# A change to a kernel

A Trainium2 kernel in Tile. Each change is traced through the code before it is run; then its result is given, and at the end why.

## The inputs

From the reference program:

~~~python
D_MODEL = 1024
BATCH = 1
SEQ = 1024
DEPTH = 1
CHUNK = 64
Q_BLOCK = 128
D_A = D_MODEL // 2
HEAD_A = 64
H_A = D_A // HEAD_A
DECAY_RANK = 64
AAA_RANK = 64
D_B = D_MODEL // 2
HEAD_B = 64
H_B = D_B // HEAD_B
RWKV_COLS = 4 * D_A + DECAY_RANK + AAA_RANK
FOX_COLS = 4 * D_B + H_B
GATE_COLS = 2 * D_MODEL
IN_COLS = RWKV_COLS + FOX_COLS + GATE_COLS
RMS_EPS = 1e-6
LNX_EPS = 64e-5
kernel_name = 'hybrid_rwkv7_fox_gated_block'
_first_inputs = setup_inputs
_narrow_inputs = setup_inputs
~~~

The reference program's inputs, by name, type and shape:

~~~text
x: float32 [1, 1024, 1024]
norm_g: float32 [1, 1024]
w_in: float32 [1, 1024, 6280]
shift_mu: float32 [1, 2176]
w_lora_up: float32 [1, 64, 512]
w0: float32 [1, 512]
a_lora_up: float32 [1, 64, 512]
a0: float32 [1, 512]
k_k: float32 [1, 512]
k_a: float32 [1, 512]
r_k: float32 [1, 8, 64]
lnx_w: float32 [1, 512]
lnx_b: float32 [1, 512]
f_bias: float32 [1, 8]
q_norm_g: float32 [1, 64]
k_norm_g: float32 [1, 64]
w_out_a: float32 [1, 512, 1024]
w_out_b: float32 [1, 512, 1024]
w_out: float32 [1, 1024, 1024]
final_norm_g: float32 [1024]
~~~

## The kernel

This version passes the check below. Parts that the changes do not touch are left out, as marked.

~~~python
# ... lines 1 to 5 stand in the diff
from concourse._compat import with_exitstack
from concourse.masks import make_identity
F32 = mybir.dt.float32
F32R = mybir.dt.float32r
I32 = mybir.dt.int32
AF = mybir.ActivationFunctionType
ALU = mybir.AluOpType
AX = mybir.AxisListType
PSUM = bass.MemoryType.PSUM
P = 128
S = 1024
D = 1024
KD = D // P
DA = 512
NP = DA // P
C = 64
NCH = S // C
HALF = 512
RMS_EPS = 1e-6
LNX_EPS = 64e-5
KAPPA = math.exp(-0.5)
COL_WD = 1536
COL_RGATE = 1664
COL_FQ = 2176
COL_FK = COL_FQ + 512
COL_FV = COL_FQ + 1024
COL_FGATE = COL_FQ + 1536
# ... lines 33 to 45 stand in the diff
    nc.vector.tensor_scalar(
        y.bitcast(I32), t.bitcast(I32), -1.0, float(0x5F3759DF), op0=ALU.mult, op1=ALU.add
    )
    for _ in range(3):
        nc.vector.tensor_mul(t, y, y)
        nc.vector.scalar_tensor_tensor(t, t, -0.5, x, op0=ALU.mult, op1=ALU.mult)
        nc.vector.scalar_tensor_tensor(y, t, 1.5, y, op0=ALU.add, op1=ALU.mult)
@with_exitstack
def kernel_body(
    ctx: ExitStack,
    tc: tile.TileContext,
    x, norm_g, w_in, shift_mu, w_lora_up, w0, a_lora_up, a0, k_k, k_a, r_k,
    lnx_w, lnx_b, f_bias, q_norm_g, k_norm_g, w_out_a, w_out_b, w_out, final_norm_g,
    out,
):
    nc = tc.nc
    x2 = x[0]
    w_in2 = w_in[0]
    cpool = ctx.enter_context(tc.tile_pool(name="cpool", bufs=1))
    wpool = ctx.enter_context(tc.tile_pool(name="wpool", bufs=2))
# ... lines 66 to 78 stand in the diff
    def add_rows(name, src):
        nonlocal n_rows
        n = src.shape[0]
        off[name] = n_rows
        nc.scalar.dma_start(rows[n_rows : n_rows + n, : src.shape[1]], src)
        n_rows += n
    def by128(v):
        return v.rearrange("(a b) -> a b", b=P)
    add_rows("g", by128(norm_g[0]))
    add_rows("mu", by128(shift_mu[0]))
    add_rows("w0", by128(w0[0]))
    add_rows("a0", by128(a0[0]))
    add_rows("kk", by128(k_k[0]))
    add_rows("ka", by128(k_a[0]))
    add_rows("lnb", by128(lnx_b[0]))
    add_rows("rk", r_k[0].rearrange("(a b) c -> a (b c)", b=2))
    for name, g in (("qg", q_norm_g), ("kg", k_norm_g)):
        off[name] = n_rows
        for h in range(2):
            nc.scalar.dma_start(rows[n_rows : n_rows + 1, 64 * h : 64 * h + 64], g)
        n_rows += 1
    col = cpool.tile([P, P], F32, tag="col", name="col")
# ... lines 101 to 118 stand in the diff
    derive("hw0", cs("w0", 0, 4), 0.5, 0.0, 4)
    derive("ha0", cs("a0", 0, 4), 0.5, 0.0, 4)
    derive("nkk", cs("kk", 0, 4), -1.0, 0.0, 4)
    derive("hkk", cs("kk", 0, 4), 0.5, 0.0, 4)
    derive("hka", cs("ka", 0, 4), 0.5, 0.0, 4)
    derive("oka", cs("ka", 0, 4), -0.5, 1.0, 4)
    gqk = cpool.tile([P, 1], F32, tag="gqk", name="gqk")
    nc.vector.scalar_tensor_tensor(gqk, cs("qg"), 0.125, cs("kg"), op0=ALU.mult, op1=ALU.mult)
    hctx = ctx.enter_context(ExitStack())
    hpool = hctx.enter_context(tc.tile_pool(name="hpool", bufs=1, side="right"))
    hTH = hpool.tile([P, KD, S], F32R, tag="hTH", name="hTH")
    hTL = hpool.tile([P, KD, S], F32R, tag="hTL", name="hTL")
    with tc.tile_pool(name="xpool", bufs=2) as xpool:
        for n in range(2):
            xts, dgs = [], []
            for j in range(4):
                t0 = n * HALF + j * P
# ... lines 136 to 141 left out
                nc.vector.tensor_scalar(
                    ss[:, 1:2], ss[:, 0:1], 1.0 / D, RMS_EPS, op0=ALU.mult, op1=ALU.add
                )
                rsqrt_newton(nc, ss[:, 2:3], ss[:, 1:2], ss[:, 3:4])
                dg = xpool.tile([P, P], F32, tag="dg", name=f"dg{n}_{j}", bufs=8)
                nc.vector.tensor_scalar(dg, ident, ss[:, 2:3], None, op0=ALU.mult)
                xts.append(xt)
                dgs.append(dg)
            for k in range(KD):
                ph = ps_pj(f"ph{n}_{k}")
                for j in range(4):
                    nc.tensor.matmul(
                        ph[:, j * P : (j + 1) * P], xts[j][:, k * P : (k + 1) * P], dgs[j],
                        start=True, stop=True,
                    )
                hs = slice(n * HALF, (n + 1) * HALF)
                nc.scalar.activation(hTH[:, k, hs], ph, AF.Copy, scale=cs("g", k))
# ... lines 159 to 169 stand in the diff
    def project(ps, wH, wL, rH, rL, n, nk=KD):
        ts_ = slice(n * HALF, (n + 1) * HALF)
        for k in range(nk):
            nc.tensor.matmul(ps, wH[:, k, :], rH[:, k, ts_], start=(k == 0), stop=False)
            nc.tensor.matmul(ps, wH[:, k, :], rL[:, k, ts_], start=False, stop=False)
            nc.tensor.matmul(ps, wL[:, k, :], rH[:, k, ts_], start=False, stop=(k == nk - 1))
    yab = dp.tile([8, P, S], F32, tag="yab", name="yab", bufs=1)
    gab = dp.tile([24, P, S], F32, tag="gab", name="gab", bufs=1)
# ... lines 178 to 192 stand in the diff
                o[:, 1:], ps[:, : HALF - 1], mu, t1[:, 1:], op0=ALU.mult, op1=ALU.add
# ... lines 194 to 200 stand in the diff
    zcol = cpool.tile([P, 1], F32, tag="zcol", name="zcol")
    nc.vector.memset(zcol, 0.0)
    ones2 = cpool.tile([P, 2], F32, tag="ones2", name="ones2")
    nc.vector.memset(ones2, 0.0)
    nc.vector.memset(ones2[0:64, 0:1], 1.0)
    nc.vector.memset(ones2[64:128, 1:2], 1.0)
    def gate_tile(j):
        def new(n):
            return opool.tile([P, HALF], F32, tag="gt", name=f"gt{j}_{n}", bufs=1)
        def store(n, t):
# ... lines 211 to 226 stand in the diff
            if j >= 20:
                nc.vector.scalar_tensor_tensor(t, t, 1.0, ps, op0=ALU.add, op1=ALU.mult)
# ... lines 229 to 237 stand in the diff
        mixpool.append(rp)
        lora = rp.tile([P, DA], F32, tag="lora", name="lora")
        nc.scalar.dma_start(lora[0:64, :], w_lora_up[0])
        nc.scalar.dma_start(lora[64:128, :], a_lora_up[0])
        lnw = rp.tile([P, DA], F32, tag="lnw", name="lnw")
        nc.scalar.dma_start(lnw, lnx_w.broadcast_to([P, DA]))
        rkb = rp.tile([P, NP, 2], F32, tag="rkb", name="rkb")
        for p in range(NP):
            nc.vector.tensor_scalar(rkb[:, p, :], ones2, cs("rk", p), None, op0=ALU.mult)
        mask = rp.tile([P, P], F32, tag="mask", name="mask")
        nc.gpsimd.memset(mask, 1.0)
        for h in range(2):
            for j in range(2):
                mm = mask[64 * h : 64 * h + 64, 64 * j : 64 * j + 64]
                nc.gpsimd.affine_select(
                    mm, mm, pattern=[[1, 64]], compare_op=ALU.is_gt if j == 0 else ALU.is_ge,
                    fill=0.0, base=0, channel_multiplier=-1,
# ... lines 255 to 262 left out
        def ew(name):
            return rp.tile([P, UC * (C + 1)], F32, tag="ew", name=name, bufs=EWB)
        def yw(name):
            return rp.tile([P, HALF], F32, tag="yw", name=name, bufs=YWB)
# ... lines 267 to 272 left out
        def bc(t, n, m):
            return t.unsqueeze(2).broadcast_to([P, n, m])
        def proj_rkv(p):
            out_ = {}
            for key, ct in (("k", 4 + p), ("r", p), ("v", 8 + p)):
                out_[key] = [
                    rp.tile([P, HALF], F32, tag=f"{key}x", name=f"{key}x{p}_{n}", bufs=XB) for n in range(2)
                ]
                mix(ct, lambda n, k=key: out_[k][n], f"{key}{p}")
            return out_
        def unit_prep(p, n, x_):
# ... lines 284 to 291 left out
            th = lora_tanh(A, dc("hw0", p), f"th{u}")
# ... lines 293 to 303 left out
            WC = rp.tile([P, UC], F32, tag="WC", name=f"WC{u}", bufs=2)
# ... lines 305 to 307 left out
            pss = ps_misc(f"pss{u}")
# ... lines 309 to 317 left out
            AR = rp.tile([P, UC, P], F32, tag="AR", name=f"AR{u}", bufs=2)
            BK = rp.tile([P, UC, P], F32, tag="BK", name=f"BK{u}")
            Q = rp.tile([P, 2, UC, P], F32, tag="Q", name=f"Q{u}", bufs=2)
            BKt = rp.tile([P, UC, 2, C], F32, tag="BKt", name=f"BKt{u}", bufs=2)
            SV = rp.tile([P, UC, 2, C], F32, tag="SV", name=f"SV{u}", bufs=2)
            TK = rp.tile([P, UC, 2, C], F32, tag="TK", name=f"TK{u}", bufs=2)
# ... lines 324 to 347 left out
            pv = ps_misc(f"pv{u}")
# ... lines 349 to 351 left out
            for e, src in ((0, A), (1, B)):
                nc.scalar.copy(SVv[B, :, e, :], pv[src].rearrange("p (b i) -> p b i", i=P))
            nc.vector.tensor_mul(ch(bV), ch(pv), bc(bon, 8, C))
            for g in range(2):
                pb = ps_misc(f"pb{u}_{g}")
                for j in range(4):
                    nc.tensor.transpose(pb[:, j * P : (j + 1) * P], BK[:, 4 * g + j, :], ident)
                nc.scalar.copy(BKt[:, 4 * g : 4 * g + 4].rearrange("p c h i -> p (c h i)"), pb)
            for h, q in ((0, A), (1, B)):
                for g in range(2):
                    psc = ps_misc(f"psc{u}_{g}_{h}")
                    for j in range(4):
                        c = 4 * g + j
                        nc.tensor.matmul(
                            psc[:, j * P : (j + 1) * P], BK[q, c, :], AR[q, c, :], start=True, stop=True
                        )
                    nc.vector.tensor_mul(
                        Q[:, h, 4 * g : 4 * g + 4, :], psc.rearrange("p (c t) -> p c t", t=P),
                        mask.unsqueeze(1).broadcast_to([P, 4, P]),
# ... lines 371 to 378 stand in the diff
                nc.sync.dma_start(
                    ld[i].transpose([1, 0, 2]), Qf[HB * i : HB * i + HB, :, HB * i : HB * i + HB]
# ... lines 381 to 413 stand in the diff
                        TKg[HB * i : HB * i + HB, h, :, HB * i : HB * i + HB],
# ... lines 415 to 421 stand in the diff
                    nc.tensor.matmul(
# ... lines 423 to 429 stand in the diff
                    nc.tensor.matmul(
                        pz[q1, g * HB : (g + 1) * HB], TW[q2, g, :], TK[q2, c, h, HB : 2 * HB], start=True, stop=True
# ... lines 432 to 465 stand in the diff
                    )
                nc.vector.tensor_copy(SV[A, c].rearrange("p h i -> p (h i)"), px[A, P : 2 * P])
                if gc < NCH - 1:
                    for h, q in ((0, A), (1, B)):
# ... lines 470 to 497 stand in the diff
            nc.vector.tensor_scalar(var, var, 1.0 / C, LNX_EPS, op0=ALU.mult, op1=ALU.add)
            rsqrt_newton(nc, rstd, var, tmp4)
            yv8 = yv.rearrange("p b h i -> p (b h) i")
            nc.vector.tensor_mul(yv8, yv8, bc(rstd, 8, C))
            yv4 = yv.rearrange("p b h i -> p b (h i)")
# ... lines 503 to 573 stand in the diff
            nc.vector.tensor_scalar(az, lff, -1.0, None, op0=ALU.mult)
            nc.vector.tensor_tensor(az, az, lff, op=ALU.min)
            nc.scalar.activation(az, az, AF.Exp)
            nc.scalar.activation(az, az, AF.Ln, bias=1.0)
            nc.vector.scalar_tensor_tensor(lff, lff, 0.0, az, op0=ALU.min, op1=ALU.subtract)
            tri = fp.tile([P, QB], F32, tag="acc", name="tri", bufs=1)
            nc.gpsimd.memset(tri, 1.0)
            nc.gpsimd.affine_select(
                tri[:, :P], tri[:, :P], pattern=[[1, P]], compare_op=ALU.is_ge, fill=0.0, base=0,
                channel_multiplier=-1,
            )
# ... lines 585 to 591 stand in the diff
            nc.vector.scalar_tensor_tensor(
                ncum.rearrange("p b h -> p (b h)"), pcs[:, 0:64], -1.0, run.rearrange("p b h -> p (b h)"),
                op0=ALU.mult, op1=ALU.subtract,
            )
        def project_qk(p):
# ... lines 597 to 604 stand in the diff
                sq = fp.tile([P, HALF], F32, tag="sq", name=name)
                nc.scalar.activation(sq, ps, AF.Square)
                for b in range(4):
                    o = o0 + 2 * (4 * n + b)
                    nc.tensor.matmul(pss[:, o : o + 2], sq[:, b * P : (b + 1) * P], ones2, start=True, stop=True)
            wH, wL = load_w(w_in2[:, COL_FK + p * P : COL_FK + (p + 1) * P], KD, f"fk{p}")
            for n in range(2):
                ps = ps_pj(f"pfk{p}_{n}")
                project(ps, wH, wL, hTH, hTL, n)
                for h, q in ((0, A), (1, B)):
                    nc.scalar.copy(KA[q, h, HS[n]], ps[q])
                    nc.vector.tensor_sub(KL[q, HS[n]], ps[q], KA[q, h, HS[n]])
                squares(ps, 16, n, f"fsk{p}_{n}")
            KAf = KA.bitcast(F32)
# ... lines 619 to 648 stand in the diff
                sums = fp.tile([P, QB], F32, tag="sums", name=f"sums{p}_{qb}", bufs=1)
                pos = []
# ... lines 651 to 658 stand in the diff
                            ks = slice(kb * P, (kb + 1) * P)
                            o = psS[:, j * QB : (j + 1) * QB]
                            nc.tensor.matmul(o, KA[:, h, ks], QA[:, h, qs], start=True, stop=False)
# ... lines 662 to 689 stand in the diff
                        PL = fp.tile([P, 2, QB], F32R, tag="PL", name=f"PL{u}_{kg}", bufs=2)
                        nc.scalar.copy(PH, sv)
# ... lines 692 to 716 stand in the diff
    mL = mp.tile([P, KD, S], F32R, tag="mL", name="mL")
    def load_wo(pool, i):
        oH = pool.tile([P, KD, HALF], F32R, tag="woH", name=f"woH{i}")
        oL = pool.tile([P, KD, HALF], F32R, tag="woL", name=f"woL{i}")
        for k in range(KD):
            t = pool.tile([P, HALF], F32, tag="wot", name=f"wot{i}_{k}", bufs=2)
            nc.sync.dma_start(t, w_out[0][k * P : (k + 1) * P, i * HALF : (i + 1) * HALF])
            nc.scalar.copy(oH[:, k, :], t)
            nc.gpsimd.tensor_sub(oL[:, k, :], t, oH[:, k, :])
        return oH, oL
    with tc.tile_pool(name="yp", bufs=1, reuse_waits="tile") as yp:
        yH = yp.tile([P, 8, S], F32R, tag="yH", name="yH")
        yL = yp.tile([P, 8, S], F32R, tag="yL", name="yL")
        for j in range(8):
            for n in range(2):
                t = yp.tile([P, HALF], F32, tag="yt", name=f"yt{j}_{n}", bufs=2)
                g = yp.tile([P, HALF], F32, tag="yg", name=f"yg{j}_{n}", bufs=2)
# ... lines 734 to 738 left out
        for c in range(KD):
# ... lines 740 to 742 left out
            for n in range(2):
                m = []
                for j, (wH, wL) in enumerate((wa_, wb_)):
                    g = yp.tile([P, HALF], F32, tag="tg", name=f"tg{c}_{n}_{j}", bufs=3)
                    nc.sync.dma_start(g, gab[8 * j + c, :, HS[n]])
                    ps = ps_pj(f"pm{c}_{n}_{j}")
# ... lines 749 to 757 left out
    zp = ctx.enter_context(tc.tile_pool(name="zp", bufs=1, reuse_waits="tile"))
# ... lines 759 to 763 left out
    for i, (oH, oL) in enumerate((wo0, wo1)):
        cols = slice(i * HALF, (i + 1) * HALF)
        for b in range(8):
            bs = slice(b * P, (b + 1) * P)
            xt = zp.tile([P, HALF], F32, tag="xz", name=f"xz{i}_{b}", bufs=2)
            nc.sync.dma_start(xt, x2[bs, cols])
            ps = ps_pj(f"pz{i}_{b}")
# ... lines 771 to 793 left out
def kernel(**inputs):
# ... lines 795 to 801 left out
    for name in _INS:
        a = _np.ascontiguousarray(inputs[name])
        arrays[f"in_{name}_dram"] = a
        args.append(nc.dram_tensor(f"in_{name}_dram", a.shape, _mybir.dt.from_np(a.dtype), kind="ExternalInput").ap())
    for i, (shape, dtype) in enumerate(_OUTS):
        dt = _mybir.dt.from_np(_np.dtype(dtype))
        args.append(nc.dram_tensor(f"out_{i}_dram", shape, dt, kind="ExternalOutput").ap())
# ... lines 809 to 812 left out
~~~

## The check

Each version is built for the chip and then run in the instruction-level simulator with its race detector on. The run must end, and the outputs must be finite and agree with the reference within bounds. A version can fail by a data race, a semaphore race, a deadlock, NaN or inf, wrong values, a read of memory that it has not written, or a refusal by the build. The simulator fills memory that was never written with NaN and refuses most reads of bytes that still belong to an earlier tile. Tile gives a tile its slot at its first write; tiles of one tag take their slots in the order in which the code first writes them, while other ready work may be reordered; a deadlock over slots is found when the kernel is built. The race detector takes semaphore waits and drains, with what follows from them, as order. Queue order serves between TensorE's matmuls and transposes, except in the row-tile case below; on another engine it does not order a compute instruction's write after an earlier compute instruction's read, whatever the distance. It also counts as data races, when nothing orders them, two engines on one PSUM bank and 32-partition quadrant, reads included; two matmuls from different row tiles of one tiling mode into one bank and quadrant; and two Pool instructions in which different Q7 cores both read or both write the same 16 partitions, the cores being counted from each operand's start partition. A wait on an engine's compute instruction covers its earlier compute instructions. Most reads of SBUF or PSUM bytes last written under another tensor's name are refused, padding included.

## Change 1, to the kernel above

~~~diff
--- before.py
+++ after.py
@@ -1,5 +1,5 @@
 import math
-from contextlib import ExitStack
+from contextlib import ExitStack, contextmanager
 import concourse.bass as bass
 import concourse.tile as tile
 from concourse import bass_isa, mybir
@@ -33,13 +33,18 @@
 COL_FF = COL_FQ + 2048
 COL_GA = 4232
 COL_GB = 5256
-EWB = 7
+PJB = 2
+FB = 1
+EWB = 5
 YWB = 2
 XB = 2
-KLB = 1
-QNB = 2
+KLB = 2
+SB = 6
+QNB = 1
 QKFIRST = False
-RFILL = [4, 5, 5, 4]
+LATER = 1000000
+T1B = 1
+RFILL = 14
 FFILL = [1, 2, 2, 1]
 def rsqrt_newton(nc, y, x, t):
     nc.vector.tensor_scalar(t.bitcast(I32), x.bitcast(I32), 1, None, op0=ALU.arith_shift_right)
@@ -66,13 +71,20 @@
     opool = ctx.enter_context(tc.tile_pool(name="opool", bufs=1))
     dp = ctx.enter_context(tc.tile_pool(name="dp", bufs=2, space=bass.MemoryType.DRAM))
     pp = ctx.enter_context(tc.tile_pool(name="pp", bufs=1, space=PSUM))
-    def ps_pj(name):
-        return pp.tile([P, HALF], F32, tag="pj", name=name, bufs=3)
-    def ps_misc(name):
-        return pp.tile([P, HALF], F32, tag="misc", name=name, bufs=2)
+    def ps_pj(name, tag="pj"):
+        return pp.tile([P, HALF], F32, tag=tag, name=name, bufs=PJB if tag == "pj" else 1)
+    def ps_misc(name, tag="misc"):
+        return pp.tile([P, HALF], F32, tag=tag, name=name, bufs=2 if tag == "misc" else 1)
+    @contextmanager
+    def order(offset):
+        tc.cur_priority += offset
+        yield
+        tc.cur_priority -= offset
     ident = cpool.tile([P, P], F32, tag="ident", name="ident")
     make_identity(nc, ident)
-    rows = cpool.tile([P, P], F32, tag="rows", name="rows")
+    rctx = ctx.enter_context(ExitStack())
+    rpool = rctx.enter_context(tc.tile_pool(name="rpool", bufs=1, side="right"))
+    rows = rpool.tile([P, P], F32, tag="rows", name="rows")
     nc.vector.memset(rows, 0.0)
     off = {}
     n_rows = 0
@@ -101,18 +113,18 @@
     pc = ps_misc("pc")
     nc.tensor.transpose(pc[:, :P], rows, ident)
     nc.vector.tensor_copy(col, pc[:, :P])
+    rctx.close()
     def cs(name, j=0, n=1):
         return col[:, off[name] + j : off[name] + j + n]
-    dcol = cpool.tile([P, 64], F32, tag="dcol", name="dcol")
     doff = {}
-    n_d = 0
+    n_d = n_rows
     def derive(name, src, m, a, n):
         nonlocal n_d
         doff[name] = n_d
-        nc.vector.tensor_scalar(dcol[:, n_d : n_d + n], src, m, a, op0=ALU.mult, op1=ALU.add)
+        nc.vector.tensor_scalar(col[:, n_d : n_d + n], src, m, a, op0=ALU.mult, op1=ALU.add)
         n_d += n
     def dc(name, j=0):
-        return dcol[:, doff[name] + j : doff[name] + j + 1]
+        return col[:, doff[name] + j : doff[name] + j + 1]
     derive("om", cs("mu", 0, 17), -1.0, 1.0, 17)
     derive("gmu", cs("mu", 13, 4), 0.5, 0.0, 4)
     derive("gom", cs("mu", 13, 4), -0.5, 0.5, 4)
@@ -159,11 +171,13 @@
                 nc.vector.scalar_tensor_tensor(
                     hTL[:, k, hs], ph, cs("g", k), hTH[:, k, hs], op0=ALU.mult, op1=ALU.subtract
                 )
-    def load_w(src, nk, name):
-        w = wpool.tile([P, KD, P], F32, tag="w", name=f"w_{name}", bufs=1)[:, :nk, :]
+    fpool = hctx.enter_context(tc.tile_pool(name="fpool", bufs=1, side="right"))
+    def load_w(src, nk, name, kind="w"):
+        pool = wpool if kind == "w" else fpool
+        wH = pool.tile([P, KD, P], F32R, tag=f"{kind}H", name=f"{kind}H_{name}", bufs=2 if kind == "w" else FB)[:, :nk, :]
+        wL = pool.tile([P, KD, P], F32R, tag=f"{kind}L", name=f"{kind}L_{name}", bufs=2 if kind == "w" else FB)[:, :nk, :]
+        w = pool.tile([P, KD, P], F32, tag=kind, name=f"{kind}_{name}", bufs=1)[:, :nk, :]
         nc.sync.dma_start(w, src.rearrange("(k p) c -> p k c", p=P))
-        wH = wpool.tile([P, KD, P], F32R, tag="wH", name=f"wH_{name}")[:, :nk, :]
-        wL = wpool.tile([P, KD, P], F32R, tag="wL", name=f"wL_{name}")[:, :nk, :]
         nc.scalar.copy(wH, w)
         nc.gpsimd.tensor_sub(wL, w, wH)
         return wH, wL
@@ -178,15 +192,16 @@
     HS = [slice(0, HALF), slice(HALF, S)]
     A, B = slice(0, 64), slice(64, 128)
     mixpool = []
-    def mix(ct, dst, name, halved=False, then=None):
-        wH, wL = load_w(w_in2[:, ct * P : (ct + 1) * P], KD, name)
-        mu = dc("gmu", ct - 13) if halved else cs("mu", ct)
-        om = dc("gom", ct - 13) if halved else dc("om", ct)
+    def mix(ct, dst, name, gate=False, then=None):
+        wH, wL = load_w(w_in2[:, ct * P : (ct + 1) * P], KD, name, "f" if gate else "w")
+        mu = dc("gmu", ct - 13) if gate else cs("mu", ct)
+        om = dc("gom", ct - 13) if gate else dc("om", ct)
+        g = "f" if gate else ""
         last = zcol
         for n in range(2):
-            ps = ps_pj(f"ps_{name}{n}")
+            ps = ps_pj(f"ps_{name}{n}", g + "pj")
             project(ps, wH, wL, hTH, hTL, n)
-            t1 = mixpool[0].tile([P, HALF], F32, tag="t1", name=f"t1_{name}{n}", bufs=2)
+            t1 = mixpool[0].tile([P, HALF], F32, tag=g + "t1", name=f"t1_{name}{n}", bufs=T1B)
             nc.scalar.activation(t1, ps, AF.Copy, scale=om)
             o = dst(n)
             nc.vector.scalar_tensor_tensor(
@@ -194,7 +209,7 @@
             )
             nc.vector.scalar_tensor_tensor(o[:, 0:1], last, mu, t1[:, 0:1], op0=ALU.mult, op1=ALU.add)
             if n == 0:
-                last = mixpool[0].tile([P, 1], F32, tag="last", name=f"last_{name}", bufs=2)
+                last = mixpool[0].tile([P, 1], F32, tag=g + "last", name=f"last_{name}", bufs=2)
                 nc.vector.tensor_copy(last, ps[:, HALF - 1 : HALF])
             if then is not None:
                 then(n, o)
@@ -211,16 +226,16 @@
             nc.scalar.dma_start(gab[j, :, HS[n]], t)
         if 16 <= j < 20:
             def silu(n, t):
-                th = mixpool[0].tile([P, HALF], F32, tag="t1", name=f"gth{j}_{n}", bufs=2)
+                th = mixpool[0].tile([P, HALF], F32, tag="ft1", name=f"gth{j}_{n}", bufs=T1B)
                 nc.scalar.activation(th, t, AF.Tanh)
                 nc.vector.scalar_tensor_tensor(t, th, 1.0, t, op0=ALU.add, op1=ALU.mult)
                 store(n, t)
-            mix(13 + j - 16, new, f"gg{j}", halved=True, then=silu)
+            mix(13 + j - 16, new, f"gg{j}", gate=True, then=silu)
             return
         c0 = COL_GA + j * P if j < 16 else COL_FGATE + (j - 20) * P
-        wH, wL = load_w(w_in2[:, c0 : c0 + P], KD, f"gg{j}")
+        wH, wL = load_w(w_in2[:, c0 : c0 + P], KD, f"gg{j}", "f")
         for n in range(2):
-            ps = ps_pj(f"ps_gg{j}_{n}")
+            ps = ps_pj(f"ps_gg{j}_{n}", "fpj")
             project(ps, wH, wL, hTH, hTL, n)
             t = new(n)
             nc.scalar.activation(t, ps, AF.Tanh, scale=0.5)
@@ -229,9 +244,10 @@
             store(n, t)
     gates = list(range(16, 20)) + list(range(16)) + list(range(20, 24))
     def fill(n):
-        for _ in range(n):
-            if gates:
-                gate_tile(gates.pop(0))
+        with order(LATER):
+            for _ in range(n):
+                if gates:
+                    gate_tile(gates.pop(0))
     UC = NCH // 2
     HB = 32
     with tc.tile_pool(name="rp", bufs=1) as rp:
@@ -371,8 +387,7 @@
                     )
             NG = 2 * UC
             lt = rp.tile([2 * NG, HB * HB], F32, tag="lt", name=f"lt{u}")
-            tt = rp.tile([2 * NG, HB * HB], F32, tag="tt", name=f"tt{u}")
-            lt3, tt3 = (t.rearrange("p (s t) -> p s t", t=HB) for t in (lt, tt))
+            lt3 = lt.rearrange("p (s t) -> p s t", t=HB)
             ld = dp.tile([2, NG, HB, HB], F32, tag="ld", name=f"ld{u}")
             Qf = Q.rearrange("p h c t -> p (h c) t")
             for i in range(2):
@@ -381,33 +396,28 @@
                 )
             nc.sync.dma_start(lt3, ld.rearrange("i g s t -> (i g) s t"))
             for g in range(2):
-                pk = ps_misc(f"pk{u}_{g}")
+                pk = ps_misc(f"pk{u}_{g}", "late")
                 pkv = pk[A].rearrange("p (c h i) -> p c h i", h=2, i=C)
                 for j in range(4):
                     c = 4 * g + j
                     for h in range(2):
                         nc.tensor.matmul(pkv[:, j, h, :], Q[B, h, c, 0:C], SV[B, c, h, :], start=True, stop=True)
                 nc.scalar.copy(TK[B, 4 * g : 4 * g + 4].rearrange("p c h i -> p (c h i)"), pk[A])
-            nc.vector.tensor_copy(tt, lt)
-            nc.vector.memset(tt[:, 0 : HB * HB : HB + 1], 1.0)
+            nc.vector.memset(lt[:, 0 : HB * HB : HB + 1], 1.0)
             for s in range(1, HB - 1):
                 m = HB - 1 - s
                 tmp = rp.tile([2 * NG, 256], F32, tag="etmp", name=f"etmp{u}_{s}", bufs=2)
                 tm = tmp[:, : s * m].rearrange("p (u t) -> p u t", t=m)
                 nc.vector.tensor_mul(
                     tm, lt3[:, s, s + 1 :].unsqueeze(1).broadcast_to([2 * NG, s, m]),
-                    tt3[:, :s, s].unsqueeze(2).broadcast_to([2 * NG, s, m]),
-                )
-                nc.vector.tensor_add(tt3[:, :s, s + 1 :], tt3[:, :s, s + 1 :], tm)
-            nc.vector.tensor_copy(lt3[:NG].transpose([0, 2, 1]), tt3[:NG])
+                    lt3[:, :s, s].unsqueeze(2).broadcast_to([2 * NG, s, m]),
+                )
+                nc.vector.tensor_add(lt3[:, :s, s + 1 :], lt3[:, :s, s + 1 :], tm)
             td = dp.tile([2, NG, HB, HB], F32, tag="td", name=f"td{u}")
-            nd = dp.tile([NG, HB, HB], F32, tag="nd", name=f"nd{u}")
-            nc.sync.dma_start(td.rearrange("i g s t -> (i g) s t"), tt3)
-            nc.sync.dma_start(nd, lt3[:NG])
+            nc.sync.dma_start(td.rearrange("i g s t -> (i g) s t"), lt3)
             TW = rp.tile([P, HALF], F32, tag="TW", name=f"TW{u}").rearrange("p (g t) -> p g t", t=HB)
             TKg = TK.rearrange("p c h t -> p h c t")
             q1, q2 = slice(0, HB), slice(HB, 2 * HB)
-            nc.sync.dma_start(TW[q1], nd.transpose([1, 0, 2]))
             for i in range(2):
                 for h in range(2):
                     nc.sync.dma_start(
@@ -415,7 +425,9 @@
                         td[i, UC * h : UC * h + UC].transpose([1, 0, 2]),
                     )
             nc.gpsimd.memset(TK[q2, :, :, 0:HB], 0.0)
-            pw = ps_misc(f"pw{u}")
+            for h in range(2):
+                nc.vector.transpose(TW[q1, UC * h : UC * h + UC, :], TKg[q1, h, :, 0:HB])
+            pw = ps_misc(f"pw{u}", "late")
             for h in range(2):
                 for c in range(UC):
                     g = UC * h + c
@@ -423,7 +435,7 @@
                         pw[q2, g * HB : (g + 1) * HB], Q[q1, h, c, HB : 2 * HB], TW[q1, g, :], start=True, stop=True
                     )
             nc.scalar.copy(TW[q2].rearrange("p c s -> p (c s)"), pw[q2, :])
-            pz = ps_misc(f"pz{u}")
+            pz = ps_misc(f"pz{u}", "late")
             for h in range(2):
                 for c in range(UC):
                     g = UC * h + c
@@ -432,34 +444,32 @@
                     )
             nc.scalar.copy(TKg[q1, :, :, HB : 2 * HB], pz[q1, :].rearrange("p (h c t) -> p h c t", h=2, t=HB))
             return dict(AR=AR, Q=Q, BKt=BKt, SV=SV, TK=TK, WC=WC, bV=bV)
-        state = {}
+        states = [rp.tile([P, 2, C], F32, tag=f"state{j}", name=f"state{j}") for j in range(2)]
+        for t in states:
+            nc.gpsimd.memset(t, 0.0)
         def unit_chain(p, n, d):
             AR, Q, BKt, SV, TK, WC = (d[k] for k in ("AR", "Q", "BKt", "SV", "TK", "WC"))
             u = f"{p}_{n}"
-            py = [
-                pp.tile([P, HALF], F32, tag=f"y{h}", name=f"py{u}_{h}")[:, : UC // 2 * C].rearrange(
-                    "p (b i) -> p b i", i=C
-                )
-                for h in range(2)
-            ]
-            st_c = state.get(p)
+            py = pp.tile([P, HALF], F32, tag="y", name=f"py{u}").rearrange("p (b h i) -> p b h i", h=2, i=C)
             for c in range(UC):
                 gc = UC * n + c
                 px = pp.tile([P, HALF], F32, tag="xus", name=f"px{u}_{c}")
                 tq = A if c % 2 == 0 else B
+                st_c, st_n = states[gc % 2], states[1 - gc % 2]
                 xs = rp.tile([64, 2, C], F32, tag="xs", name=f"xs{u}_{c}", bufs=2)
                 if gc == 0:
                     nc.vector.tensor_copy(xs, TK[B, 0])
                 else:
-                    for h, q in ((0, A), (1, B)):
-                        nc.tensor.matmul(px[q, 0:C], AR[q, c, 0:C], st_c[q], start=True, stop=True)
-                    for h, q in ((0, A), (1, B)):
-                        nc.vector.tensor_add(xs[:, h, :], px[q, 0:C], TK[B, c, h, :])
-                    for h, q in ((0, A), (1, B)):
-                        nc.tensor.matmul(py[h][tq, c // 2, :], AR[q, c, C:], st_c[q], start=True, stop=False)
+                    nc.tensor.matmul(px[A, 0:P], AR[:, c, 0:C], st_c.rearrange("p h i -> p (h i)"), start=True, stop=True)
+                    nc.vector.tensor_add(xs, px[A, 0:P].rearrange("p (h i) -> p h i", h=2), TK[B, c])
+                    nc.tensor.matmul(
+                        py[tq, c // 2].rearrange("p h i -> p (h i)"), AR[:, c, C:],
+                        st_c.rearrange("p h i -> p (h i)"), start=True, stop=False,
+                    )
                     if gc < NCH - 1:
                         ws = rp.tile([P, C], F32, tag="ws", name=f"ws{u}_{c}", bufs=2)
-                        nc.scalar.activation(ws, st_c, AF.Copy, scale=WC[:, c : c + 1])
+                        for h, q in ((0, A), (1, B)):
+                            nc.scalar.activation(ws[q], st_c[q, h, :], AF.Copy, scale=WC[q, c : c + 1])
                 for h in range(2):
                     nc.tensor.matmul(
                         px[A, P + h * C : P + (h + 1) * C], TK[A, c, h, :], xs[:, h, :], start=True, stop=True
@@ -470,28 +480,25 @@
                         nc.tensor.matmul(
                             px[q, 2 * P : 2 * P + C], BKt[:, c, h, :], SV[:, c, h, :], start=True, stop=True
                         )
-                    st_n = rp.tile([P, C], F32, tag="state", name=f"st{u}_{c}", bufs=2)
-                    if gc == 0:
-                        nc.vector.tensor_scalar(st_n, px[:, 2 * P : 2 * P + C], WC[:, 0:1], None, op0=ALU.mult)
-                    else:
-                        nc.vector.scalar_tensor_tensor(
-                            st_n, px[:, 2 * P : 2 * P + C], WC[:, c : c + 1], ws, op0=ALU.mult, op1=ALU.add
-                        )
-                    st_c = st_n
+                    for h, q in ((0, A), (1, B)):
+                        o = px[q, 2 * P : 2 * P + C]
+                        if gc == 0:
+                            nc.vector.tensor_scalar(st_n[q, h, :], o, WC[q, 0:1], None, op0=ALU.mult)
+                        else:
+                            nc.vector.scalar_tensor_tensor(
+                                st_n[q, h, :], o, WC[q, c : c + 1], ws[q], op0=ALU.mult, op1=ALU.add
+                            )
                 for h in range(2):
                     nc.tensor.matmul(
-                        py[h][tq, c // 2, :], Q[:, h, c, C:], SV[:, c, h, :], start=(gc == 0), stop=True
-                    )
-            state[p] = st_c
+                        py[tq, c // 2, h, :], Q[:, h, c, C:], SV[:, c, h, :], start=(gc == 0), stop=(gc == 0 or h == 1)
+                    )
             yv = yw(f"yv{u}").rearrange("p (b h i) -> p b h i", h=2, i=C)
             st = rp.tile([P, 4, 8], F32, tag="st", name=f"stat{u}")
             mean, var, rstd, tmp4 = (st[:, j, :] for j in range(4))
             meanv = mean.rearrange("p (b h) -> p b h", h=2)
-            for h in range(2):
-                nc.vector.tensor_reduce(meanv[:, :, h], py[h], axis=AX.X, op=ALU.add)
+            nc.vector.tensor_reduce(meanv, py, axis=AX.X, op=ALU.add)
             nc.vector.tensor_scalar(mean, mean, 1.0 / C, None, op0=ALU.mult)
-            for h in range(2):
-                nc.vector.tensor_sub(yv[:, :, h, :], py[h], bc(meanv[:, :, h], 4, C))
+            nc.vector.tensor_sub(yv, py, meanv.unsqueeze(3).broadcast_to([P, 4, 2, C]))
             yq = yw(f"yq{u}")
             nc.scalar.activation(yq, yv.rearrange("p b h i -> p (b h i)"), AF.Square)
             nc.vector.tensor_reduce(var, ch(yq), axis=AX.X, op=ALU.add)
@@ -503,71 +510,81 @@
             nc.vector.tensor_mul(yv4, yv4, lnw[:, p * P : (p + 1) * P].unsqueeze(1).broadcast_to([P, 4, P]))
             yvf = yv.rearrange("p b h i -> p (b h i)")
             nc.vector.tensor_add(yvf, yvf, d["bV"])
-            pt = pp.tile([P, HALF], F32, tag="xus", name=f"pt{u}")
+            pt = ps_misc(f"pt{u}", "late")
             for j in range(4):
                 nc.tensor.transpose(pt[:, j * P : (j + 1) * P], yv4[:, j, :], ident)
             yo = yw(f"yo{u}")
             nc.scalar.activation(yo, pt, AF.Identity, bias=cs("lnb", p))
             nc.sync.dma_start(yab[p, :, HS[n]], yo)
-        x_ = proj_rkv(0)
-        for p in range(NP):
-            for n in range(2):
-                d = unit_prep(p, n, x_)
-                unit_chain(p, n, d)
-            if p + 1 < NP:
-                x_ = proj_rkv(p + 1)
-            fill(RFILL[p])
+        units = [(p, n) for p in range(NP) for n in range(2)]
+        fill(RFILL)
+        xs_ = {0: proj_rkv(0)}
+        ds = {units[0]: unit_prep(0, 0, xs_[0])}
+        for i, (p, n) in enumerate(units):
+            if i + 1 < len(units):
+                p1, n1 = units[i + 1]
+                ds[p1, n1] = unit_prep(p1, n1, xs_[p1])
+                if n1 == 1 and p1 + 1 < NP:
+                    xs_[p1 + 1] = proj_rkv(p1 + 1)
+            with order(-LATER):
+                unit_chain(p, n, ds.pop((p, n)))
     HD = 64
     QB = 256
     with tc.tile_pool(name="fp", bufs=1, reuse_waits="tile") as fp:
-        VH = fp.tile([P, 8, 4, 192], F32R, tag="VH", name="VH")
-        VL = fp.tile([P, 8, 4, 192], F32R, tag="VL", name="VL")
-        nc.gpsimd.memset(VH[:, :, :, 64:128].bitcast(F32), 1.0)
-        nc.gpsimd.memset(VL[:, :, :, 64:128].bitcast(F32), 0.0)
+        vparts = {}
         fb = fp.tile([P, 8], F32, tag="fb", name="fb")
         nc.scalar.dma_start(fb, f_bias.broadcast_to([P, 8]))
         lf = fp.tile([P, 8, 8], F32, tag="lf", name="lf")
         ncum = fp.tile([P, 8, 8], F32, tag="ncum", name="ncum")
-        def project_v():
+        def project_v(cb):
             VC = 264
             KH = KD // 2
-            for cb in range(2):
-                ncol = 256 if cb == 0 else VC
-                c0 = COL_FV + 256 * cb
-                parts = []
-                for kh in range(2):
-                    rs_ = slice(kh * KH * P, (kh + 1) * KH * P)
-                    w = wpool.tile([P, KH, VC], F32, tag="w", name=f"wv{cb}_{kh}", bufs=1)[:, :, :ncol]
+            ncol = VC if cb == 0 else 256
+            c0 = COL_FV + 256 * cb
+            vs_ = []
+            for g in range(2):
+                p = 2 * cb + g
+                VH = fp.tile([P, 8, 192], F32R, tag="VH", name=f"VH{p}", bufs=3)
+                VL = fp.tile([P, 8, 192], F32R, tag="VL", name=f"VL{p}", bufs=3)
+                nc.gpsimd.memset(VH[:, :, 64:128].bitcast(F32), 1.0)
+                nc.gpsimd.memset(VL[:, :, 64:128].bitcast(F32), 0.0)
+                vparts[p] = VH, VL
+                vs_.append((VH, VL))
+            parts = []
+            for kh in range(2):
+                rs_ = slice(kh * KH * P, (kh + 1) * KH * P)
+                wH = wpool.tile([P, KH, VC], F32R, tag="wH", name=f"wvH{cb}_{kh}", bufs=2)[:, :, :ncol]
+                wL = wpool.tile([P, KH, VC], F32R, tag="wL", name=f"wvL{cb}_{kh}", bufs=2)[:, :, :ncol]
+                w = wpool.tile([P, KH, VC], F32, tag="w", name=f"wv{cb}_{kh}", bufs=1)[:, :, :ncol]
+                nc.sync.dma_start(
+                    w[:, :, 0:256], w_in2[rs_, c0 : c0 + 256].rearrange("(k p) c -> p k c", p=P)
+                )
+                if cb == 0:
                     nc.sync.dma_start(
-                        w[:, :, 0:256], w_in2[rs_, c0 : c0 + 256].rearrange("(k p) c -> p k c", p=P)
-                    )
-                    if cb == 1:
-                        nc.sync.dma_start(
-                            w[:, :, 256:VC], w_in2[rs_, COL_FF : COL_FF + 8].rearrange("(k p) c -> p k c", p=P)
-                        )
-                    wH = wpool.tile([P, KH, VC], F32R, tag="wH", name=f"wvH{cb}_{kh}")[:, :, :ncol]
-                    wL = wpool.tile([P, KH, VC], F32R, tag="wL", name=f"wvL{cb}_{kh}")[:, :, :ncol]
-                    nc.scalar.copy(wH, w)
-                    nc.vector.tensor_sub(wL, w, wH)
-                    parts.append((wH, wL))
-                for b in range(8):
-                    bs = slice(b * P, (b + 1) * P)
-                    pv = ps_pj(f"pfv{cb}_{b}")
-                    o = pv[:, :ncol]
-                    for k in range(KD):
-                        wH, wL = parts[k // KH]
-                        kk = k % KH
-                        nc.tensor.matmul(o, hTH[:, k, bs], wH[:, kk, :], start=(k == 0), stop=False)
-                        nc.tensor.matmul(o, hTH[:, k, bs], wL[:, kk, :], start=False, stop=False)
-                        nc.tensor.matmul(o, hTL[:, k, bs], wH[:, kk, :], start=False, stop=(k == KD - 1))
-                    pvv = pv[:, 0:256].rearrange("p (g h i) -> p g h i", g=2, h=2)
-                    for h in range(2):
-                        vs = slice(128 * h, 128 * h + 64)
-                        vh = VH[:, b, 2 * cb : 2 * cb + 2, vs]
-                        nc.scalar.copy(vh, pvv[:, :, h, :])
-                        nc.vector.tensor_sub(VL[:, b, 2 * cb : 2 * cb + 2, vs], pvv[:, :, h, :], vh)
-                    if cb == 1:
-                        nc.vector.tensor_add(lf[:, b, :], pv[:, 256:VC], fb)
+                        w[:, :, 256:VC], w_in2[rs_, COL_FF : COL_FF + 8].rearrange("(k p) c -> p k c", p=P)
+                    )
+                nc.scalar.copy(wH, w)
+                nc.gpsimd.tensor_sub(wL, w, wH)
+                parts.append((wH, wL))
+            for b in range(8):
+                bs = slice(b * P, (b + 1) * P)
+                pv = ps_pj(f"pfv{cb}_{b}")
+                o = pv[:, :ncol]
+                for k in range(KD):
+                    wH, wL = parts[k // KH]
+                    kk = k % KH
+                    nc.tensor.matmul(o, hTH[:, k, bs], wH[:, kk, :], start=(k == 0), stop=False)
+                    nc.tensor.matmul(o, hTH[:, k, bs], wL[:, kk, :], start=False, stop=False)
+                    nc.tensor.matmul(o, hTL[:, k, bs], wH[:, kk, :], start=False, stop=(k == KD - 1))
+                pvv = pv[:, 0:256].rearrange("p (g h i) -> p g h i", g=2, h=2)
+                for g, (VH, VL) in enumerate(vs_):
+                    vh = VH[:, b, :].rearrange("p (c i) -> p c i", i=64)[:, 0:3:2, :]
+                    nc.scalar.copy(vh, pvv[:, g])
+                    nc.vector.tensor_sub(
+                        VL[:, b, :].rearrange("p (c i) -> p c i", i=64)[:, 0:3:2, :], pvv[:, g], vh
+                    )
+                if cb == 0:
+                    nc.vector.tensor_add(lf[:, b, :], pv[:, 256:VC], fb)
         def forget():
             lff = lf.rearrange("p b h -> p (b h)")
             az = fp.tile([P, 64], F32, tag="az", name="az")
@@ -585,7 +602,7 @@
             pcs = ps_misc("pcs")
             nc.tensor.matmul(pcs[:, 0:64], tri[:, :P], lff, start=True, stop=True)
             nc.tensor.matmul(pcs[:, 64:128], tri[:, P:], lff, start=True, stop=True)
-            run = fp.tile([P, 8, 8], F32, tag="run", name="run")
+            run = fp.tile([P, 8, 8], F32, tag="az", name="run")
             nc.vector.memset(run[:, 0, :], 0.0)
             for b in range(1, 8):
                 nc.vector.tensor_add(run[:, b, :], pcs[:, 56 + 8 * b : 64 + 8 * b], run[:, b - 1, :])
@@ -597,8 +614,7 @@
             KA = fp.tile([P, 2, S], F32R, tag="KA", name=f"KA{p}", bufs=2)
             QA = fp.tile([P, 2, S], F32R, tag="QA", name=f"QA{p}", bufs=2)
             KL = fp.tile([P, S], F32R, tag="KL", name=f"KL{p}", bufs=KLB)
-            qn = [fp.tile([P, HALF], F32, tag="qn", name=f"qn{p}_{n}", bufs=QNB) for n in range(2)]
-            ssq = fp.tile([P, 2, 32], F32, tag="ssq", name=f"ssq{p}")
+            ssq = fp.tile([P, 2, 32], F32, tag="az", name=f"ssq{p}")
             rr = fp.tile([P, 32], F32, tag="rr", name=f"rr{p}", bufs=2)
             pss = pp.tile([P, HALF], F32, tag="xus", name=f"fss{p}")
             def squares(ps, o0, n, name):
@@ -619,30 +635,34 @@
             nc.sync.dma_start(KAf[B, 0, :], KAf[A, 0, :])
             nc.sync.dma_start(KAf[A, 1, :], KAf[B, 1, :])
             wH, wL = load_w(w_in2[:, COL_FQ + p * P : COL_FQ + (p + 1) * P], KD, f"fq{p}")
+            ms, tmp = ssq[:, 0, :], ssq[:, 1, :]
+            def rstd(e):
+                nc.vector.tensor_scalar(ms[:, e], pss[:, e], 1.0 / HD, RMS_EPS, op0=ALU.mult, op1=ALU.add)
+                rsqrt_newton(nc, rr[:, e], ms[:, e], tmp[:, e])
+            rstd(slice(16, 32))
             for n in range(2):
                 ps = ps_pj(f"pfq{p}_{n}")
                 project(ps, wH, wL, hTH, hTL, n)
-                nc.vector.tensor_scalar(qn[n], ps, gqk, None, op0=ALU.mult)
+                qn = fp.tile([P, HALF], F32, tag="qn", name=f"qn{p}_{n}", bufs=QNB)
+                nc.vector.tensor_scalar(qn, ps, gqk, None, op0=ALU.mult)
                 squares(ps, 0, n, f"fsq{p}_{n}")
-            ms, tmp = ssq[:, 0, :], ssq[:, 1, :]
-            nc.vector.tensor_scalar(ms, pss[:, 0:32], 1.0 / HD, RMS_EPS, op0=ALU.mult, op1=ALU.add)
-            rsqrt_newton(nc, rr, ms, tmp)
-            for n in range(2):
+                rstd(slice(8 * n, 8 * n + 8))
                 rb = fp.tile([P, HALF], F32, tag="sq", name=f"rb{p}_{n}")
                 nc.vector.tensor_copy(
                     rb.rearrange("p (g i) -> p g i", i=HD),
                     rr[:, 8 * n : 8 * n + 8].unsqueeze(2).broadcast_to([P, 8, HD]),
                 )
-                pq = pp.tile([P, HALF], F32, tag="xus", name=f"fpq{p}_{n}")
+                pq = ps_misc(f"fpq{p}_{n}")
                 for j in range(4):
                     js = slice(j * P, (j + 1) * P)
                     nc.tensor.transpose(pq[:, js], rb[:, js], ident)
-                nc.vector.tensor_mul(qn[n], qn[n], pq)
+                nc.vector.tensor_mul(qn, qn, pq)
                 for h, q, qo in ((0, A, B), (1, B, A)):
-                    nc.scalar.copy(QA[q, h, HS[n]], qn[n][q])
-                    nc.vector.tensor_sub(QA[qo, h, HS[n]], qn[n][q], QA[q, h, HS[n]])
+                    nc.scalar.copy(QA[q, h, HS[n]], qn[q])
+                    nc.vector.tensor_sub(QA[qo, h, HS[n]], qn[q], QA[q, h, HS[n]])
             return KA, QA, KL, rr[:, 16:32].rearrange("p (b h) -> p b h", h=2)
         def attend(p, KA, QA, KL, sk):
+            VH, VL = vparts[p]
             for qb in range(4):
                 nb = 2 * qb + 2
                 qs = slice(qb * QB, (qb + 1) * QB)
@@ -651,8 +671,11 @@
                 for h, q, qo in ((0, A, B), (1, B, A)):
                     hd = 2 * p + h
                     u = f"{p}_{qb}_{h}"
-                    Sx = fp.tile([P, 8, QB], F32, tag="S", name=f"S{u}", bufs=2)[:, :nb, :]
+                    acc = fp.tile([P, QB], F32, tag="acc", name=f"acc{u}", bufs=1)
+                    Sx = []
                     for kg in range(nb // 2):
+                        sx = fp.tile([P, 2, QB], F32, tag="S", name=f"S{u}_{kg}", bufs=SB)
+                        Sx.append(sx)
                         psS = ps_misc(f"psS{u}_{kg}")
                         for j in range(2):
                             kb = 2 * kg + j
@@ -662,28 +685,30 @@
                             nc.tensor.matmul(o, KL[q, ks], QA[q, h, qs], start=False, stop=True)
                             if j == 0:
                                 nc.scalar.activation(
-                                    Sx[:, kb, :], o, AF.Identity, bias=ncum[:, kb, hd : hd + 1],
+                                    sx[:, j, :], o, AF.Identity, bias=ncum[:, kb, hd : hd + 1],
                                     scale=sk[:, kb, h : h + 1],
                                 )
                             else:
                                 nc.vector.tensor_scalar(
-                                    Sx[:, kb, :], o, sk[:, kb, h : h + 1], ncum[:, kb, hd : hd + 1],
+                                    sx[:, j, :], o, sk[:, kb, h : h + 1], ncum[:, kb, hd : hd + 1],
                                     op0=ALU.mult, op1=ALU.add,
                                 )
                             if kg == qb:
                                 w = P if j == 0 else QB
                                 nc.gpsimd.affine_select(
-                                    Sx[:, kb, :w], Sx[:, kb, :w], pattern=[[1, w]], compare_op=ALU.is_ge,
+                                    sx[:, j, :w], sx[:, j, :w], pattern=[[1, w]], compare_op=ALU.is_ge,
                                     fill=-1e30, base=-P * j, channel_multiplier=-1,
                                 )
-                    acc = fp.tile([P, QB], F32, tag="acc", name=f"acc{u}", bufs=1)
-                    nc.vector.tensor_reduce(acc, Sx.transpose([0, 2, 1]), axis=AX.X, op=ALU.max)
+                            if kb == 1:
+                                nc.vector.tensor_max(acc, sx[:, 0, :], sx[:, 1, :])
+                            elif kb > 1:
+                                nc.vector.tensor_max(acc, acc, sx[:, j, :])
                     mx = fp.tile([P, QB], F32, tag="mx", name=f"mx{u}", bufs=1)
                     nc.gpsimd.partition_all_reduce(mx, acc, P, bass_isa.ReduceOp.max)
-                    po = pp.tile([P, HALF], F32, tag=f"y{h}", name=f"po{u}")[:, :QB]
+                    po = pp.tile([P, HALF], F32, tag="y" if h else "late", name=f"po{u}")[:, :QB]
                     vs = slice(64 * h, 64 * h + P)
                     for kg in range(nb // 2):
-                        sv = Sx[:, 2 * kg : 2 * kg + 2, :]
+                        sv = Sx[kg]
                         nc.vector.tensor_sub(sv, sv, mx.unsqueeze(1).broadcast_to([P, 2, QB]))
                         nc.scalar.activation(sv, sv, AF.Exp)
                         PH = fp.tile([P, 2, QB], F32R, tag="PH", name=f"PH{u}_{kg}", bufs=2)
@@ -692,25 +717,27 @@
                         nc.vector.tensor_sub(PL, sv, PH)
                         for j in range(2):
                             kb = 2 * kg + j
-                            nc.tensor.matmul(po, VH[:, kb, p, vs], PH[:, j, :], start=(kb == 0), stop=False)
-                            nc.tensor.matmul(po, VH[:, kb, p, vs], PL[:, j, :], start=False, stop=False)
-                            nc.tensor.matmul(po, VL[:, kb, p, vs], PH[:, j, :], start=False, stop=(kb == nb - 1))
+                            nc.tensor.matmul(po, VH[:, kb, vs], PH[:, j, :], start=(kb == 0), stop=False)
+                            nc.tensor.matmul(po, VH[:, kb, vs], PL[:, j, :], start=False, stop=False)
+                            nc.tensor.matmul(po, VL[:, kb, vs], PH[:, j, :], start=False, stop=(kb == nb - 1))
                     nc.scalar.copy(sums[q], po[qo])
                     pos.append(po)
                 nc.vector.reciprocal(sums, sums)
                 for h, q in ((0, A), (1, B)):
                     nc.vector.tensor_mul(sums[q], pos[h][q], sums[q])
                 nc.sync.dma_start(yab[4 + p, :, qs], sums)
-        project_v()
+        project_v(0)
         forget()
         qk = project_qk(0)
+        fill(24)
         for p in range(4):
-            nxt = project_qk(p + 1) if p < 3 and QKFIRST else None
-            attend(p, *qk)
-            if p < 3 and not QKFIRST:
+            if p < 3:
                 nxt = project_qk(p + 1)
+            with order(-LATER):
+                attend(p, *qk)
             qk = nxt
-            fill(FFILL[p])
+            if p == 0:
+                project_v(1)
     hctx.close()
     mp = ctx.enter_context(tc.tile_pool(name="mp", bufs=1, side="right", reuse_waits="tile"))
     mH = mp.tile([P, KD, S], F32R, tag="mH", name="mH")
~~~

### Trace

1. Hunks in order.
- Imports and constants: `contextmanager`; EWB 7 to 5, KLB 2, SB 6, QNB 1, T1B 1, RFILL 14.
- PSUM helpers take a tag; `order` shifts the priority; `rows` moves to a right-side pool that closes.
- `dcol` is folded into `col`.
- `load_w` gains the kind "f" in `fpool`; `mix` and the gates use `fpj`, `ft1`, `flast`.
- `fill` runs at LATER.
- Prep: `tt` and `nd` go, `lt` is updated in place, `TW[q1]` comes from a DVE transpose, and pk, pw, pz move to "late".
- Chain: two persistent block-diagonal states, one `py` bank, `pt` in "late".
- The driver preps unit i+1 before chain i.
- Attention: V per pair (bufs=3), `project_v(cb)`, `run` and `ssq` in "az", per-slice `rstd`, `pq` in misc, split S tiles, po in "late"/"y".

2. PSUM count. pj 2, misc 2, late 1, xus 1, y 1, fpj 1 make 8 banks of 2 KiB. Exactly full.

3. `col` width. Rows: g 8, mu 17, w0, a0, kk, ka, lnb, rk 4 each (24), qg, kg 2, so 51. Derived: om 17 and eight groups of 4, so 49. The end is 100 of 128. `nc.vector.tensor_copy(col, pc[:, :P])` precedes every derive, and `n_d = n_rows` starts past the raw values, so none is overwritten. `rows` is last read by the transpose into `pc`, before `rctx.close()`.

4. SBUF in the attention phase, per partition.
- Right: hTH+hTL 65536, fpool 3×4096 = 12288; 77824.
- Left: w, wH, wL at 4×264×4 = 4224, five slots, 21120; gt 2048; cpool about 1120; 24288.
- fp: VH/VL 6×6144 = 36864; KA, QA 32768; KL 8192; qn, sq 4096; S 6×2048 = 12288; acc, mx, sums 3072; PH, PL 8192; small tiles about 1056; 106528.
- The sum is 208640, against about 208 KiB (the Trainium skill's SBUF page: 224 less 16 KiB). About 4.2 KB remain.
The rp phase has left-out tiles and its total cannot be formed. Its visible change is small: +12288 +2048 +512 +64, against -4160 -4096 -2048 -768.

5. Does a gate left over for the fp phase reach `mixpool[0]` after rp closes? Gates 16..19 and 0..9 are the first 14. The ten left are 10..15 and 20..23; neither kind enters `if 16 <= j < 20`. Only `fpool`, `opool` and `fpj` are used, and these are open.

6. Gate slots. In a mix gate with ft1 bufs=1, `t1` is last read by the write of `o[:, 0:1]`, before `th` is first written. fpj n=0 is last read by the copy into `last`. No cycle.

7. In-place elimination on `lt`. Step s reads row s right of the diagonal and column s of rows :s, and writes rows :s from column s+1. For s=1: row 0 gets columns 2.., and row 1 is intact. For s=15: rows 0..14 change, tmp 15×16 = 240 of 256. For s=30: m=1, column 31. Row s changes only at steps above s, so what it reads is the original L. The diagonal memset touches none of these. Values equal the old `tt`.

8. `nc.vector.transpose(TW[q1, ...], TKg[q1, h, :, 0:HB])`. The old path gave TW[a,g,b] = T[g,b,a]. The DMA at i=0 puts T[g][s,t] at TKg[s,h,c,t], and is issued earlier in code, so the read follows it. Each of the 8 blocks is 32×32, which is the size the Trainium skill's Vector page gives for this transpose, SBUF to SBUF. Both halves fill g 0..15. Whether the builder accepts the strided three-dimension operand at four bytes is not stated; nothing printed speaks against it.

9. States. Both are zeroed; only `st_n[q, h, :]` is later written, so off-diagonal blocks stay 0. `AR[:, c, 0:C]` with K=128 against 128 columns gives head h in columns 64h.., the old sum plus zeros. gc=0 writes states[1]; gc=1 reads states[1], writes states[0]; gc=15 reads states[1] and writes none; the next p writes states[1] again, a tracked write after read. Unit n=1 starts at gc=8 and reads states[0], written at gc=7. Correct.

10. `py` written bits. For c=2 the state matmul (start=True, 128 columns, partitions 0-63) clears the bank's bits in quadrants 0 and 1 and sets its own; then h=0 and h=1 add with start=False. Could that start harm block c=0? Only bits are cleared, and c=0's group is already finished in queue order. Odd c uses quadrants 2 and 3. At gc=0 each head starts its own complete write; h=1's clear leaves h=0's data. h=0 never carries stop when gc>0, and last_mm has no effect on the chip. All these matmuls have K=128, so no differing row tiles meet in the bank.

11. `px`: K=128 into px[A,0:128], the DVE add, then TK with K=64, then BKt. Each follows the previous through `xs` or `SV`, so TensorE cannot overlap them.
`tensor_add(xs, px, TK[B, c])` has one PSUM and one SBUF input, which is legal.

12. Slot order across prep and chain. "late": pk1, pw1, pz1, then pt0, then pk2. pz1 needs nothing of chain 0 beyond possible slots in AR, Q, BKt, SV, TK, WC; all have bufs=2, so prep 1 takes the second. Chain 0 up to `pt0` uses xus, y, xs, ws, yw, st. Prep 2 waits for chain 0, which depends only on prep 0 and the queue of "late". Where bV lives is left out; in a one-slot tag, bV1 would wait for chain 0's add, which needs nothing of prep 1 in the printed lines. The ew use with 5 slots is also left out.
kx, rx, vx: `proj_rkv(p+1)` comes after prep (p,1), so the slots free.

13. V. cb=0 writes pairs 0 and 1 and the forget columns (264 wide), before `forget()`. cb=1 comes after attend(0): VH2 takes slot three, VH3 waits for VH0, released by attend(0). `[:, 0:3:2, :]` selects columns 0-63 and 128-191; the memset fills 64-127. Every byte read by `vs` is written.

14. Query and key. KA, QA, KL and rr have two slots: `project_qk(2)` waits for attend(0), already earlier in code. `rstd(slice(16, 32))` reads pss 16..31, written by squares(16). The q slices 8n..8n+7 are written by squares(0, n). "az": az dies before run, run before ssq.

15. attend. At kb==1 the max reads both halves after their selects; acc is then complete, and later kb add to it. nb is at least 2. S: at most 4 tiles per head of 6 slots, and `acc` of head 1 waits only for the reduce of head 0. po h=0 in "late", h=1 in "y", both released by the final multiplies. No circular wait.

16. Weighing. No certain or probable fault was found. The riskiest new access is the shared `py` bank with its block-diagonal start, closed by `start=True, stop=False` covering both heads before either Q·SV add. Remaining doubt lies in unseen prep tiles (EWB=5, rp space) and the strided DVE transpose. The forecast is a pass.

Verdict before the run: it passes the check (chance of passing: 77 in 100).

### Result

The version passed the check.

## Why change 1 passed

A near version deadlocked:

~~~text
DeadlockException: Deadlock detected!
Tile VH3_7510 (needed by I-7512, InstMemset from kernel.py::548) is waiting for a slot of tag 'VH' of pool 'fp' (bufs=3); all of that tag's slots are held by VH0_5658, VH1_5662, VH2_7506.
Tile VL3_7511 (needed by I-7513, InstMemset from kernel.py::549) is waiting for a slot of tag 'VL' of pool 'fp' (bufs=3); all of that tag's slots are held by VL0_5659, VL1_5663, VL2_7507.
Tile KL1_6788 (needed by I-6824, InstTensorTensor from kernel.py::631) is waiting for a slot of tag 'KL' of pool 'fp' (bufs=1); all of that tag's slots are held by KL0_5944.
[cut]
~~~

From that version to this one (the hunks that bear on the fault; 3 others are left out):

~~~diff
--- before.py
+++ after.py
@@ -39,5 +39,6 @@
 YWB = 2
 XB = 2
-KLB = 1
+KLB = 2
+SB = 6
 QNB = 1
 QKFIRST = False
@@ -671,6 +672,9 @@
                     hd = 2 * p + h
                     u = f"{p}_{qb}_{h}"
-                    Sx = fp.tile([P, 8, QB], F32, tag="S", name=f"S{u}", bufs=2)[:, :nb, :]
+                    acc = fp.tile([P, QB], F32, tag="acc", name=f"acc{u}", bufs=1)
+                    Sx = []
                     for kg in range(nb // 2):
+                        sx = fp.tile([P, 2, QB], F32, tag="S", name=f"S{u}_{kg}", bufs=SB)
+                        Sx.append(sx)
                         psS = ps_misc(f"psS{u}_{kg}")
                         for j in range(2):
~~~

The order over slots in the attention phase could most easily have broken. `project_qk(p + 1)` now stands before `attend(p, *qk)`, and `order(-LATER)` cannot reverse the first writes within one tag.

The near version had `KLB = 1`. Its message says KL1 waits for the slot held by KL0, which only `attend(0)` releases. The rest of the cycle is likely this. The two `pfk1` tiles keep both `pj` slots until `tensor_sub(KL[...])` runs, so `pfq1_0` cannot start. Without it there are no query squares, no `rb`, and no first write of `fpq1_0` in `misc`. The `psS` tiles of `attend(0)` come after `fpq1_0` in that tag, so KL0 is never released. VH3 waiting for VH0 follows from the same stall.

`KLB = 2` gives KL1 its own slot. KL2 then waits for KL0, whose readers stand earlier in the code. Splitting `Sx` offsets this in SBUF: S falls from 16384 to 12288 bytes and KL grows by 4096. No run of the larger S with two KL slots is shown; by the sum of step 4 it would come to 212736 of about 212,800 bytes.

The kernel before the change also had `KLB = 1`, but `QKFIRST = False` put `project_qk(p + 1)` after `attend`, and `pq` used `xus`. The deciding rule, first writes in code order within a tag, is the stated Tile rule. The message confirms the slot holders.

On a chip. No chip run of this version is shown, and a pass in the simulator leaves that open.

The trace in hindsight. Step 14 decided it with "KA, QA, KL and rr have two slots". Step 15's "No circular wait" is right, but it never follows `misc`, where `fpq1_0` precedes the `psS` tiles of `attend(0)`; step 16 ranks `py` as riskiest instead. Recounted: 100 columns in `col`, eight banks, 208640 bytes. The result settles the builder's acceptance of the strided transpose in step 8 and the space and left-out `ew` and bV slots in steps 4 and 12, which rested on left-out lines.

To carry over. When a producer for iteration p+1 is moved ahead of the consumer of iteration p, check that each tile the consumer still holds has a second slot, and follow the PSUM tags that both share in code order.
